# A change to a kernel

A Trainium2 kernel in raw Bass. Each change is traced through the code before it is run; then its result is given, and at the end why.

## The inputs

From the reference program:

~~~python
D_MODEL = 1024
BATCH = 1
SEQ = 256
DEPTH = 2
CHUNK = 64
MEM_LEN = 256
Q_BLOCK = 128
N_MIXERS = 2
DA_HEADS = 6
DA_HEAD_DIM = 64
DA_WIDTH = DA_HEADS * 2 * DA_HEAD_DIM
HG_HEADS = 6
HG_KEY_DIM = 128
HG_VAL_DIM = 128
HG_KEY_WIDTH = HG_HEADS * HG_KEY_DIM
HG_VAL_WIDTH = HG_HEADS * HG_VAL_DIM
MEM_HEADS = 4
MEM_HEAD_DIM = 64
MEM_WIDTH = MEM_HEADS * MEM_HEAD_DIM
MIX_WIDTH = DA_WIDTH + MEM_WIDTH
D_FF_DENSE = 2816
N_EXPERTS = 8
TOP_K = 2
D_FF_EXPERT = 3584
EPS = 1e-6
MASK_VALUE = -1e30
N_A = (DEPTH + 1) // 2
N_B = DEPTH // 2
F32 = jnp.float32
RET_HEADS = 4
RET_DK = 256
RET_DV = 512
RET_CHUNK = 128
MLA_HEADS = 8
MLA_NOPE = 128
MLA_ROPE = 64
MLA_V = 128
MLA_Q_RANK = 256
MLA_KV_RANK = 256
ATTN_Q_BLOCK = 128
MOBA_HEADS = 16
MOBA_DH = D_MODEL // MOBA_HEADS
MOBA_BLOCK = 256
MOBA_TOPK = 3
MOBA_Q_CHUNK = 32
ROPE_THETA = 10000.0
LN_EPS = 1e-5
RMS_EPS = 1e-6
NEG = -1e30
DN_ALPHA = (2.0 * DEPTH) ** 0.25
DN_BETA = (8.0 * DEPTH) ** -0.25
N_ODD = DEPTH // 2
def setup_inputs(seed=0):
    out = dict(first_inputs(seed))
    for name, value in second_inputs(seed + 1).items():
        if name != "x":
            out[name + "_2"] = value
    for name, value in third_inputs(seed + 2).items():
        if name != "x":
            out[name + "_3"] = value
    return out
def setup_inputs(seed=0):
    import zlib
    import numpy as np
    out = dict(_drawn_inputs(seed))
    spreads = {}
    factors = {'a_mem_norm': 8.0,
     'b_out_norm': 3.324,
     'b_mem_norm': 8.0,
     'q_norm_even_2': 8.0,
     'kv_norm_even_2': 8.0,
     'norm_post_3': 2.958,
     'mlstm_conv_b_3': 2.692}
    for name, (base, spread) in spreads.items():
        noise = np.random.default_rng([zlib.crc32(name.encode()), seed]).standard_normal(out[name].shape)
        drawn = base * np.exp(spread * noise) if base else spread * noise
        out[name] = __import__('jax').numpy.asarray(drawn.astype(out[name].dtype))
    for name, factor in factors.items():
        out[name] = (out[name] * factor).astype(out[name].dtype)
    return out
~~~

## The kernel

This version passes the check below. Parts that the changes do not touch are left out, as marked.

~~~python
from contextlib import ExitStack, contextmanager
import numpy as np
import concourse.bass as bass
from concourse import mybir
F32 = mybir.dt.float32
F32R = mybir.dt.float32r
I32 = mybir.dt.int32
U32 = mybir.dt.uint32
ACT = mybir.ActivationFunctionType
ALU = mybir.AluOpType
AX_X = mybir.AxisListType.X
ds = bass.ds
P = 128
S = 256
TT = S // P
D = 1024
DC = D // P
SLOTS = 3
# ... lines 19 to 43 left out
    for half in (64, 32, 16, 8, 4, 2, 1):
# ... lines 45 to 55 left out
    half = np.zeros((P, P))
# ... lines 57 to 69 left out
    c["slots"] = np.tile(np.arange(float(S)), (P, 1))
    return {k: np.ascontiguousarray(v.reshape(v.shape[0], -1), dtype=np.float32) for k, v in c.items()}
def column_table():
    rows, at = [], {}
    def add(key, name, offset, n):
        at[key] = sum(r[2] for r in rows)
# ... lines 76 to 98 left out
        self.eng, self.sem, self.n = eng, sem, 0
# ... lines 100 to 105 left out
        self.nc, self.block, self.stack, self.n = nc, block, stack, 0
    def sem(self, name):
        s = self.stack.enter_context(self.nc.semaphore(name, num=STAGE_SEMS[self.n]))
        self.n += 1
        return s
@contextmanager
def stage(k, name):
    nc = k.nc
    with ExitStack() as stack:
        with nc.Block(no_gpsimd_drain=True) as block:
            st = Stage(nc, block, stack)
            st.name = name
            yield st
        if st.n:
            nc.all_engine_barrier(sems_to_clear=range(STAGE_SEMS[0], STAGE_SEMS[0] + st.n))
def run(kind, w, c0, src, evict, on="act", count=1, width=512, nk=DC, k0=0, acc=1, n=S, tiles=TT,
        rows=P, loads=None, bias=None, pieces=None, source=None):
    half = nk // 2
# ... lines 124 to 131 left out
    r.source = source or (src if callable(src) else lambda p: src)
    r.kind, r.src, r.evict, r.on, r.count, r.width, r.nk = kind, src, evict, on, count, width, nk
    r.acc, r.n, r.tiles, r.rows, r.loads, r.bias = acc, n, tiles, rows, loads or whole, bias
    r.split = isinstance(src, tuple)
# ... lines 136 to 139 left out
    r.by_rows = r.split and kind == "T" and r.parts == 2
# ... lines 141 to 151 left out
        for kk in range(nk):
# ... lines 153 to 159 left out
class Stream:
    def __init__(self, k):
        self.k = k
        self.jobs = []
# ... lines 164 to 166 left out
        self.at = 0
# ... lines 168 to 177 left out
        m, per = Fields(), r.per_turn
# ... lines 179 to 184 left out
        m.bank, m.before = group % SLOTS, i + group // SLOTS
        m.halves = i * (per * r.parts) + (r.halves + j * r.parts)
# ... lines 187 to 214 left out
    def round_weights(self, act, m, halves=(0, 1)):
# ... lines 216 to 227 left out
    def rest_of_weights(self, dve, m, halves=(0, 1)):
        k = self.k
        for h in halves[0:m.r.parts]:
            dve.wait_ge(k.hi_ready, m.halves + (h + 1))
            b = h + 2 - m.r.parts
            src = m.r.part_view(k.ring[:, m.slot, :], m.j, h)
            k.nc.vector.tensor_tensor(self.part(k.w_lo, b, m), src, self.part(k.w_hi, b, m).bitcast(F32),
                                      ALU.subtract).then_inc(k.lo_ready, 1)
# ... lines 236 to 246 left out
    def begins_early(self, i):
        return 0 < i < len(self.jobs) and self.jobs[i][0].parts == 2 and self.jobs[i][0].kind != "routed"
    def open_stage(self, prepare):
        prepare(self.place(self.jobs[self.at][0], 0, 0), (1,) if self.begins_early(self.at) else (0, 1))
# ... lines 251 to 257 stand in the diff
        for step in side.get(1, ()):
            step()
        for n, r in enumerate(runs):
# ... lines 261 to 268 left out
            for p in range(trips * SLOTS, r.count):
                if p + 1 < r.count:
# ... lines 271 to 282 stand in the diff
            pe.wait_ge(k.panel_loaded[m.slot], (m.uses + 1) * 32)
        if begins and nonzero(m.before):
            pe.wait_ge(k.group_read[m.bank], m.before)
        src = r.source(m.p)
        nk, width = r.part_shape(m.j)
        for h in range(max(r.parts, 1)):
            if r.split:
                pe.wait_ge(k.lo_ready, m.halves + (h + 1))
# ... lines 291 to 296 left out
            for o in range(width // P if r.kind == "F" else r.tiles):
# ... lines 298 to 300 left out
                else:
                    at = 0 if r.by_rows else h * width
                    out = k.ps[0:r.rows, 2 * m.bank + o, at:at + width]
                first_row = h * nk if r.by_rows else 0
# ... lines 305 to 310 stand in the diff
                        if r.kind == "F":
# ... lines 312 to 317 left out
                if r.bias is not None and closes:
                    row = r.bias(m.p)[:, at:at + width]
                    last = nc.tensor.matmul(out, k.ones_row[0:1, 0:P], row, start=False, stop=True)
# ... lines 321 to 327 stand in the diff
            if r.on == which and m.j % r.acc == r.acc - 1:
                eng.wait_ge(k.panel_used, m.number + 1)
                q = m.p if r.acc == 1 else m.j // r.acc
                r.evict(nc, k.ps[:, 2 * m.bank:2 * m.bank + 2, :], q).then_inc(k.group_read[m.bank], 1)
# ... lines 332 to 337 stand in the diff
                for q in range(len(source)):
                    steps.setdefault("act", {}).setdefault(q, []).append(lambda q=q: high_parts(q))
# ... lines 340 to 342 left out
            def high_parts(q):
                values, high, _ = source[q]
                for i, at in quads(q):
                    if at.start < values.shape[1]:
                        nc.scalar.activation(high[:, at, :], values[:, at, :], ACT.Copy).then_inc(source_high, 1)
            def low_parts(q):
                values, high, low = source[q]
                for i, at in quads(q):
                    if at.start < values.shape[1]:
                        nc.vector.wait_ge(source_high, 2 * q + i + 1)
                        nc.vector.tensor_tensor(low[:, at, :], values[:, at, :], high[:, at, :].bitcast(F32),
                                                ALU.subtract).then_inc(self.source_split, 1)
            @st.block.sync
            def _(sp):
                for dst, src in extra:
                    sp.dma_start(dst, src).then_inc(extra_loaded, 16)
                self.ahead(sp)
                if extra:
                    sp.wait_ge(extra_loaded, 16 * len(extra))
# ... lines 362 to 373 stand in the diff
            def _(act):
                self.each_with_next(act, runs, lambda m, halves=(0, 1): self.round_weights(act, m, halves),
                                    lambda m: evict(act, m, "act"), steps.get("act", {}))
# ... lines 377 to 383 stand in the diff
                    for step in steps["pool"]:
                        step()
        self.at += 1
def to_features(dst, c0=0, func=ACT.Copy, chunks=4, bias=None, scale=1.0):
    def evict(nc, banks, p):
# ... lines 389 to 398 left out
def to_tokens(dst, f0=0, width=512):
    def evict(nc, banks, p):
        return nc.scalar.activation(dst[:, :, ds(p * 512 + f0, width)], banks[:, :, 0:width], ACT.Copy)
    return evict
def add_to_residual(x, alpha=None):
    def evict(nc, banks, p):
        at = x[:, :, ds(p * 512, 512)]
        if alpha is None:
            return nc.vector.tensor_tensor(at, at, banks[:, :, :], ALU.add)
        return nc.vector.scalar_tensor_tensor(at, at, alpha, banks[:, :, :], ALU.mult, ALU.add)
# ... lines 409 to 414 stand in the diff
        squares_summed, mean_ready = st.sem("squares_summed"), st.sem("mean_ready")
        root_ready, scaled = st.sem("root_ready"), st.sem("scaled")
        transposed, dve_order = st.sem("transposed"), st.sem("dve_order")
        high_ready = st.sem("high_ready")
        y = k.xn if gain is not None else x
        split = isinstance(out, tuple)
        high = out[0] if split else out
        def chunk(c):
            return k.ps[:, c // 2, (c % 2) * S:(c % 2 + 1) * S]
        if zeros is not None:
            @st.block.gpsimd
            def _(pool):
                nc.gpsimd.memset(zeros, 0.0)
        @st.block.scalar
        def _(act):
            if gain is not None:
                for t in range(TT):
                    squares = k.ps[:, 4 + 2 * t:6 + 2 * t, :].rearrange("p b n -> p (b n)")
                    last = nc.scalar.activation(squares, x[:, t, :], ACT.Square, accum_out=k.stat[:, t:t + 1])
                last.then_inc(squares_summed, 1)
                act.wait_ge(mean_ready, 1)
                nc.scalar.activation(k.stat[:, 4:6], k.stat[:, 2:4], ACT.Sqrt).then_inc(root_ready, 1)
            for c in range(DC):
# ... lines 438 to 440 left out
                else:
                    last = nc.scalar.activation(high[:, c, :], chunk(c), ACT.Identity, scale=gain(c),
                                                bias=shift(c) if shift else 0.0)
# ... lines 444 to 475 left out
        def _(pe):
            if gain is not None:
                pe.wait_ge(scaled, TT)
            for c in range(DC):
                for t in range(TT):
                    last = nc.tensor.transpose(k.ps[:, c // 2, (c % 2) * S + t * P:(c % 2) * S + (t + 1) * P],
                                               y[:, t, c * P:(c + 1) * P], k.ident[:, :])
                if c % 2:
                    last.then_inc(transposed, 1)
def feature_norm(k, name, x, heads, per, out, tmp, eps, pieces, center=False, gain=None, one_gain=None, shift=None,
                 gate=None):
# ... lines 487 to 490 left out
        root_ready, dve_order, scaled = st.sem("root_ready"), st.sem("dve_order"), st.sem("scaled")
# ... lines 492 to 594 left out
def unit(scores, values, scale=1.0, mask=None, causal=False, n=S, factor=None, floor=False):
    u = Fields()
    u.scores, u.values, u.scale, u.mask, u.n, u.factor, u.floor = scores, values, scale, mask, n, factor, floor
# ... lines 598 to 753 left out
def swiglu_run(w_gate_up, w_down, experts, ff):
    gu = ff // 256
    tiles = ff // P
    down = -(-tiles // 4)
    per = gu + down
# ... lines 759 to 762 left out
    def expert_loads(e, c):
# ... lines 764 to 766 left out
        f0, half = (c - gu) * 4, rows(c) // 2
# ... lines 768 to 775 left out
    r.kind, r.count, r.per_turn, r.acc, r.parts = "experts", experts * per, per, 1, 2
    r.expert_loads, r.part_view = expert_loads, part_view
    r.part_shape = lambda j: (DC, 256) if j % per < gu else (rows(j % per), 512)
    r.gu, r.tiles, r.experts, r.rows = gu, tiles, experts, rows
    return r
def modulation_sums(k, st, w, v):
# ... lines 782 to 791 left out
    def add(i):
# ... lines 793 to 803 left out
                nc.vector.wait_ge(order, i + 1)
# ... lines 805 to 811 stand in the diff
    assert r.experts == 1 or (per % SLOTS == 0 and gu % 2 == 0)
    def over_experts(eng, body):
        body(0)
        if r.experts > 1:
            with eng.Fori(1, r.experts - 1) as e:
                body(e)
            body(r.experts - 1)
    def later(e, c=0):
        return not isinstance(e, int) or e > 0 or c > 0
    def with_next(e, prepare, panel):
        last = isinstance(e, int) and e == r.experts - 1
        for c in range(per):
            if c + 1 < per or not last:
                prepare(stream.place(r, e, c + 1))
            else:
                stream.first_of_next(prepare)
# ... lines 828 to 836 stand in the diff
                sp.dma_start(dst, src).then_inc(extra_loaded, 16)
            stream.ahead(sp)
            if extra:
                sp.wait_ge(extra_loaded, 16 * len(extra))
        if beside:
            @st.block.gpsimd
            def _(pool):
                for i in range(24):
# ... lines 845 to 850 stand in the diff
                    for h in range(2):
                        pe.wait_ge(k.lo_ready, m.halves + (h + 1))
                        w_hi, w_lo = stream.part(k.w_hi, h, m), stream.part(k.w_lo, h, m)
                        if c < gu:
                            if h == 0 and later(e, c // 2):
                                pe.wait_ge(product_ready, e * gu + (c - 1))
# ... lines 857 to 862 stand in the diff
                                                                start=(kk == 0 and i == 0),
                                                                stop=(kk == DC - 1 and i == 2))
# ... lines 865 to 872 stand in the diff
                                for t in range(TT):
# ... lines 874 to 881 left out
        def _(act):
            def expert(e):
                def panel(c):
                    if c < gu:
                        act.wait_ge(k.panel_used, e * per + (r.first + c + 1))
                        if later(e, c // 2):
                            act.wait_ge(product_ready, e * gu + (c - 1))
# ... lines 889 to 896 stand in the diff
                def panel(c):
                    if c < gu:
                        tile = lambda t: t[:, 2 * c:2 * c + 2, :].rearrange("p f n -> p (f n)")
                        dve.wait_ge(silu_ready, e * gu + (c + 1))
                        if later(e, c // 2):
                            dve.wait_ge(hidden_ready, e * gu + (c - 1))
                        nc.vector.tensor_tensor(raw[:, c % 2, :], gated[:, c % 2, :], k.ps[:, 2 * (c % 2) + 1, :],
                                                ALU.mult).then_inc(product_ready, 1)
                        dve.wait_ge(product_ready, e * gu + (c + 1))
                        nc.vector.tensor_copy(tile(hidden[0]), raw[:, c % 2, :]).then_inc(hidden_high_ready, 1)
                        dve.wait_ge(hidden_high_ready, e * gu + (c + 1))
                        nc.vector.tensor_tensor(tile(hidden[1]), raw[:, c % 2, :], tile(hidden[0]).bitcast(F32),
                                                ALU.subtract).then_inc(hidden_ready, 1)
# ... lines 910 to 929 stand in the diff
RANK_TILES = [2 if S * 2 // (r + 1) > P else 1 for r in range(EXPERTS)]
# ... lines 931 to 933 left out
    r.kind, r.count, r.per_turn, r.acc, r.parts = "routed", EXPERTS * PANELS, PANELS, 1, 2
# ... lines 935 to 938 left out
def plan_routed(k, v):
# ... lines 940 to 942 left out
    v.hidden = {2: (pair("hidden_hi", 0, 28), pair("hidden_lo", 7168, 28)),
                1: (one_tile("hidden_one_hi", 0, 28), one_tile("hidden_one_lo", 3584, 28))}
# ... lines 945 to 947 left out
    half = lambda pair_: tuple(x.rearrange("p c (s n) -> p (c s) n", s=2)[:, 0:DC, :] for x in pair_)
# ... lines 949 to 953 left out
    v.gated = a(18432, 2, 512)
    v.gain_row = v.gated.rearrange("p c n -> p (c n)")
    v.one_hot, v.slots_of = a(19456, 2), pair("slots_of", 19968, 2)
    v.slot_numbers = a(20480, 1)[:, 0, :]
    v.grid = a(20736, 8, 8)
    v.rank_of = a(20800, 8, 8)
    v.chosen, v.place, v.at, v.share = (a(20864 + 16 * i, 2, 8) for i in range(4))
    v.counts, v.ranks, v.order_f = (a(20928 + 8 * i, 1, 8)[:, 0, :] for i in range(3))
def routed_experts(k, v, x, final_gain):
    nc, stream = k.nc, k.stream
    r = stream.jobs[stream.at][0]
    first = stream.place(r, 0, 0)
# ... lines 966 to 976 left out
    def high(g, h):
        b = buffer(g, h)
        return k.w_hi[:, b, :] if b < 2 else v.w_hi_more[b - 2]
    def low(g, h):
        b = buffer(g, h)
        return k.w_lo[:, b, :] if b < 2 else v.w_lo_more[b - 2]
    def raw(g, h):
        return k.ring[:, (r.first + g) % SLOTS, h * (SLOT // 2):(h + 1) * (SLOT // 2)]
    def buffer_free(eng, g, h):
        back = 2 if four(g - 2) else 1
        if h == 0:
            eng.wait_ge(k.first_half_used, r.pairs + g - back + 1)
        else:
            eng.wait_ge(k.panel_used, r.first + g - back + 1)
# ... lines 991 to 996 left out
        return [g + ahead_of(e)] if g + ahead_of(e) < panels else []
# ... lines 998 to 1004 stand in the diff
        transposed, hidden_high, hidden_ready = st.sem("transposed"), st.sem("hidden_high"), st.sem("hidden_ready")
        y_high, y_ready, returned, added = st.sem("y_high"), st.sem("y_ready"), st.sem("returned"), st.sem("added")
# ... lines 1007 to 1012 left out
        def _(sp):
            sp.wait_ge(order_ready, 1)
            for e in range(EXPERTS):
                expert = sp.value_load(k.order[0:1, e:e + 1], min_val=0, max_val=EXPERTS - 1)
                for c in range(PANELS):
                    g = e * PANELS + c
                    m = stream.place(r, e, c)
                    if g < SLOTS:
                        sp.wait_ge(k.panel_used, m.number - (SLOTS - 1))
                    else:
                        sp.wait_ge(k.lo_ready, r.halves + 2 * (g - SLOTS) + 2)
# ... lines 1024 to 1029 left out
            sp.wait_ge(picks_made, fills_before(EXPERTS))
            sp.dma_start(k.rows[:, 0, :], final_gain).then_inc(final_loaded, 16)
# ... lines 1032 to 1042 stand in the diff
                n = tiles(e) * P
                pe.wait_ge(one_hot_ready, e + 1)
                for i, (d0, d1) in enumerate(fills(e)):
# ... lines 1046 to 1053 left out
                    last.then_inc(picks_made, 1)
# ... lines 1055 to 1104 left out
            def down(e, c):
# ... lines 1106 to 1109 left out
                hidden = v.hidden[n]
                for h in range(2):
                    pe.wait_ge(k.lo_ready, r.halves + 2 * g + h + 1)
# ... lines 1113 to 1126 left out
            nc.tensor.matmul(k.ps[:, 0, 8:16], k.ones[:, :], v.chosen[:, 0, :], start=True, stop=False)
            nc.tensor.matmul(k.ps[:, 0, 8:16], k.upper[:, :], v.chosen[:, 1, :], start=False, stop=True)
# ... lines 1129 to 1135 stand in the diff
                for c in range(GATE_PANELS):
# ... lines 1137 to 1151 left out
        def _(act):
            def split(g, h):
# ... lines 1154 to 1342 left out
        def _(sp):
            for dst, src in pairs:
                sp.dma_start(dst, src).then_inc(loaded, 16)
            sp.wait_ge(loaded, 16 * len(pairs))
# ... lines 1347 to 1349 left out
        squares_summed, mean_ready = st.sem("squares_summed"), st.sem("mean_ready")
        root_ready, dve_order = st.sem("root_ready"), st.sem("dve_order")
        @st.block.scalar
        def _(act):
            for t in range(TT):
                squares = k.ps[:, 2 * t:2 * t + 2, :].rearrange("p b n -> p (b n)")
                last = nc.scalar.activation(squares, x[:, t, :], ACT.Square, accum_out=k.stat[:, t:t + 1])
            last.then_inc(squares_summed, 1)
            act.wait_ge(mean_ready, 1)
            nc.scalar.activation(k.stat[:, 4:6], k.stat[:, 2:4], ACT.Sqrt).then_inc(root_ready, 1)
# ... lines 1360 to 1384 left out
    v.levels, v.level_masks, v.decays = a(12288, 9, P), a(13440, 8, P), a(14464, 16, P)
# ... lines 1386 to 1392 left out
    v.cat_parts = (v.cat, k.pair_part("cat_hi", 4096, 8), k.pair_part("cat_lo", 2048, 8))
    s = k.stream
    runs = []
# ... lines 1396 to 1444 left out
        def _(sp):
            sp.dma_start(k.x[:, :, :], w["x"].rearrange("(t p) d -> p t d", p=P)).then_inc(loaded, 16)
            sp.dma_start(v.mem_tok, w["mem"].rearrange("(t p) d -> p t d", p=P)).then_inc(loaded, 16)
            for dst, name in small:
                sp.dma_start(dst[:, :], c[name]).then_inc(loaded, 16)
            k.stream.load_range(sp, 0, SLOTS)
            sp.wait_ge(loaded, 16 * (2 + len(small)))
        @st.block.scalar
        def _(act):
            act.wait_ge(zeroed, 1)
            for dst, src in pieces[0::2]:
                act.dma_start(dst, src).then_inc(rows_loaded, 16)
            for i, name in enumerate(("a_lam_q1", "a_lam_k1", "a_lam_q2", "a_lam_k2")):
                act.dma_start(lam[:, i, :], w[name].flatten().partition_broadcast(P)).then_inc(lam_loaded, 16)
            act.wait_ge(lam_sums, 1)
            nc.scalar.activation(k.small[:, 2:4], k.small[:, 0:2], ACT.Exp).then_inc(lam_exps, 1)
        @st.block.gpsimd
        def _(pool):
            pool.wait_ge(zeroed, 1)
            for dst, src in pieces[1::2]:
                pool.dma_start(dst, src).then_inc(more_rows_loaded, 16)
        @st.block.tensor
        def _(pe):
            pe.wait_ge(rows_loaded, 16 * len(pieces[0::2]))
            pe.wait_ge(more_rows_loaded, 16 * len(pieces[1::2]))
            pe.wait_ge(loaded, 16 * (2 + len(small)))
            for i in range(5):
                last = nc.tensor.transpose(k.ps[:, i // 4, (i % 4) * P:(i % 4 + 1) * P], v.rows[:, i, :], k.ident[:, :])
            last.then_inc(transposed, 1)
# ... lines 1474 to 1513 left out
        def _(act):
            o = Order(act, act_order)
            nc.scalar.activation(v.k_tok.rearrange("p t n -> p (t n)"), fz, ACT.Sigmoid,
                                 scale=-1.0).then_inc(keys_ready, 1)
            o(nc.scalar.activation(t1, fz, ACT.Abs))
            o(nc.scalar.activation(t1, t1, ACT.Exp, scale=-1.0))
            nc.scalar.activation(t1, t1, ACT.Ln, bias=1.0).then_inc(log_ready, 1)
# ... lines 1521 to 1536 left out
            o(nc.vector.tensor_tensor(ada, k.ps[:, 6, 0:24], k.cols[:, COL["shift"]:COL["shift"] + 24], ALU.add))
# ... lines 1538 to 1552 left out
        levels = v.levels.rearrange("p l t -> p (l t)")
# ... lines 1554 to 1646 left out
def block1(k, w, c, v):
    nc, s = k.nc, k.stream
# ... lines 1649 to 1657 stand in the diff
        for m in range(2):
# ... lines 1659 to 1662 left out
        groups.append((us, 0, P, v.cat[:, h, :], None))
    attention(k, "diff_attention", groups + memory_groups(k, v.qm, v.km[0], v.vm[0], v.cat), v.work)
# ... lines 1665 to 1686 stand in the diff
MLA_HEADS, MLA_NOPE, MLA_ROPE, MLA_V = 8, 128, 64, 128
# ... lines 1688 to 1696 left out
def plan_block2(k, w):
# ... lines 1698 to 1700 left out
    v.squares, v.cat, v.decay = a(0, 16), a(12288, 24), a(16384, 8)
    v.angle, v.turned, v.cos, v.sin = a(12288, 3), k.xn.rearrange("p t (c n) -> p (t c) n", n=S)[:, 0:4, :], a(18432, 3), a(19200, 3)
# ... lines 1703 to 1721 left out
    def split(w_, head, lo, hi, heads):
        return grouped_loads(w_, 2, heads, hi - lo, lambda rows, p: rows.rearrange("p (h c) -> p h c", c=head)[
            :, heads * p:heads * (p + 1), lo:hi])
    scale = (MLA_NOPE + MLA_ROPE) ** -0.5
# ... lines 1726 to 1731 left out
    hi, lo = k.pair_part("cat_even_hi", 0, 24), k.pair_part("cat_even_lo", 12288, 24)
    eight = lambda x, q: x[:, 8 * q:8 * q + 8, :]
    v.cat_parts = [(eight(v.cat, q), eight(hi, q), eight(lo, q)) for q in range(3)]
# ... lines 1735 to 1780 left out
def rotation(k, st, pieces, partner, cos, sin, turned, first, tables_ready=None):
    nc = k.nc
    j = cos.shape[1]
    runs = k.stream.jobs[k.stream.at]
    flat = [(r, p) for r in runs for p in range(r.count)]
    turned_ready, turned_used, rotated = st.sem("turned_ready"), st.sem("turned_used"), st.sem("rotated")
    def turn(i):
        x, panel = pieces[i]
        if panel is not None:
            m = k.stream.place(flat[panel][0], 0, flat[panel][1])
            nc.tensor.wait_ge(k.group_read[m.bank], m.before + 1)
        if i:
            nc.tensor.wait_ge(turned_used, i)
        for c in range(x.shape[1]):
            last = nc.tensor.matmul(k.ps[:, 6 + c // 2, (c % 2) * S:(c % 2 + 1) * S], partner[:, :],
                                    x[:, c, :], start=True, stop=True)
        last.then_inc(turned_ready, 1)
# ... lines 1798 to 1809 left out
        banks = k.ps[:, 6:8, :].rearrange("p b (h n) -> p (b h) n", h=2)[:, 0:n, :]
# ... lines 1811 to 1820 left out
    steps = rotation(k, st, pieces, k.pair_rot, v.cos[:, 0:2, :], v.sin[:, 0:2, :], v.turned, 6, tables_ready)
# ... lines 1822 to 1855 left out
        def _(dve):
            for h in range(RET_HEADS):
                dve.wait_ge(scores_ready, h + 1)
                if h >= 2:
                    dve.wait_ge(out_ready, h - 1)
                nc.vector.tensor_tensor(v.weights[:, 2 * (h % 2):2 * (h % 2) + 2, :],
                                        k.ps[:, h % 2, :].rearrange("p (b n) -> p b n", b=2),
                                        v.decay[:, 2 * h:2 * h + 2, :], ALU.mult).then_inc(decayed, 1)
        @st.block.scalar
        def _(act):
            for h in range(RET_HEADS):
                act.wait_ge(out_ready, h + 1)
                nc.scalar.activation(v.cat[:, 4 * h:4 * h + 4, :].rearrange("p c n -> p (c n)"),
                                     k.ps[:, 4 + 2 * (h % 2):6 + 2 * (h % 2), :].rearrange("p b n -> p (b n)"),
                                     ACT.Copy).then_inc(out_read, 1)
def layer_norm_rows(k, name, w_gain, w_bias, x, extra=()):
# ... lines 1872 to 1874 left out
        squares_summed, variance_ready, root_ready = (st.sem("squares_summed"), st.sem("variance_ready"),
                                                      st.sem("root_ready"))
        extra_loaded = st.sem("extra_loaded") if extra else None
        @st.block.sync
        def _(sp):
            for dst, src in extra:
                sp.dma_start(dst, src).then_inc(extra_loaded, 16)
            if extra:
                sp.wait_ge(extra_loaded, 16 * len(extra))
# ... lines 1884 to 1914 left out
def block2(k, w, c, v, extra=()):
# ... lines 1916 to 1946 left out
LSTM_HEADS, QK_CONV, CONF_K = 4, 4, 31
# ... lines 1948 to 1965 left out
    v.w2, v.hidden, v.hidden_tok = a(19904, 4, P), a(20416, 4, 2 * N_CMP), k.xn[:, 0:1, 0:512]
# ... lines 1967 to 1975 left out
    def T(c0, dst, row_, count=1, width=512):
# ... lines 1977 to 2000 left out
        def evict(nc, banks, p):
            at = v.mg[:, ds(p * 4 + b * 8, 4), :]
            return nc.vector.tensor_tensor(at, at, banks.rearrange("p b (h n) -> p (b h) n", h=2), ALU.mult)
# ... lines 2004 to 2018 left out
    steps, at = {}, 0
# ... lines 2020 to 2024 left out
def causal_conv(k, st, x_pad, out, taps, key, work, rounds, counts, bias=None, ready=None):
    n = out.shape[1]
    engine, sems = k.nc.vector, {}
# ... lines 2028 to 2031 left out
    for c, _, t1 in work:
# ... lines 2033 to 2153 left out
    nc, stream = k.nc, k.stream
    run_ = stream.jobs[stream.at][0]
# ... lines 2156 to 2158 left out
    steps, done = causal_conv(k, st, v.qk_pad, v.qk, QK_CONV, "conv", [(c, 0, QK_CONV) for c in range(16)], 4,
                              [(q, 11) for q in range(6, 12)], ready=ready)
# ... lines 2161 to 2166 left out
def conformer_conv(k, st, v, work, counts, ready=None):
# ... lines 2168 to 2170 left out
    nc, stream = k.nc, k.stream
# ... lines 2172 to 2179 left out
        at = slice(4 * p, 4 * p + 4)
        nc.vector.tensor_tensor(v.u_pad[:, at, CONF_K - 1:], v.ba[:, at, :], v.bb[:, at, :],
                                ALU.mult).then_inc(input_ready, 1)
    steps = conformer_conv(k, st, v, [(3, 0, CONF_K), (2, 0, CONF_K)], [(3, 13), (4, 17), (5, 14), (6, 18)],
                           ready=lambda engine, c: engine.wait_ge(input_ready, 2))
# ... lines 2185 to 2203 left out
        def _(act):
            act.dma_start(v.w2, w["nsa_cmp_w2_3"].rearrange("j (k p) c -> p (j k) c", p=P)).then_inc(loaded, 16)
            nc.scalar.activation(v.g3, v.g3, ACT.Sigmoid)
            act.wait_ge(loaded, 16)
# ... lines 2208 to 2210 left out
        ready, turned, hidden_ready = st.sem("ready"), st.sem("turned"), st.sem("hidden_ready")
# ... lines 2212 to 2230 left out
        def _(dve):
            dve.wait_ge(turned, 1)
            nc.vector.tensor_copy(v.hidden.rearrange("p c n -> p (c n)"),
                                  k.ps[:, 2, 0:8 * N_CMP]).then_inc(hidden_ready, 1)
            dve.wait_ge(ready, 1)
            nc.vector.tensor_copy(v.kc[:, 0, :], k.ps[:, 0, 0:2 * N_CMP])
            dve.wait_ge(ready, 2)
            nc.vector.tensor_copy(v.vc[0:N_CMP, :, :].rearrange("p g n -> p (g n)"), k.ps[0:N_CMP, 1, 0:2 * P])
def merge_steps(k, st, v):
    nc = k.nc
    added = st.sem("added")
# ... lines 2242 to 2251 left out
    steps = {2 * b + p + 2: [lambda b=b, p=p: add(b, p)] for b in (1, 2) for p in range(2)}
# ... lines 2253 to 2270 left out
        def _(dve):
            nc.vector.tensor_tensor(k.x, k.x, v.o_tok, ALU.add)
def block3(k, w, c, v):
# ... lines 2274 to 2283 left out
        k, st, v, [(c, 0, CONF_K) for c in (4, 5, 6, 7)],
# ... lines 2285 to 2289 left out
    feature_norm(k, "conformer_norm", v.u, 1, 8, v.yb, v.squares_b, 1e-5,
                 [((0, 1), (t * P, (t + 1) * P)) for t in range(TT)], center=True,
                 gain=lambda i: column(k, "conf_ln_g_3", i), shift=lambda i: column(k, "conf_ln_b_3", i), gate=v.bz)
# ... lines 2293 to 2305 left out
    s.stage("branches", side=lambda st: merge_steps(k, st, v), source=v.branches,
            extra=[(k.rows[:, 0, :], w["norm_post_3"].flatten().partition_broadcast(P))])
# ... lines 2308 to 2311 left out
def build(nc, w, c, out, parts=(1, 2, 3)):
    k = Fields()
    k.nc = nc
    def sb(name, shape, dt=F32):
        return nc.alloc_sbuf_tensor(name, shape, dt)
    k.ring = sb("ring", [P, SLOTS, SLOT])
    k.w_hi, k.w_lo = sb("w_hi", [P, 2, SLOT // 2], F32R), sb("w_lo", [P, 2, SLOT // 2], F32R)
    k.x, k.xn = sb("x_tokens", [P, TT, D])[:, :, :], sb("xn", [P, TT, D])[:, :, :]
# ... lines 2320 to 2328 left out
    k.ident, k.ones, k.upper = sb("ident", [P, P]), sb("ones", [P, P]), sb("upper", [P, P])
    k.pair_rot, k.half_rot = sb("pair_rot", [P, P]), sb("half_rot", [P, P])
    k.ones_n, k.causal, k.freq = sb("ones_n", [P, P]), sb("causal", [P, TT * S]), sb("freq", [P, 3])
# ... lines 2332 to 2337 stand in the diff
    k.eps = lambda e: k.eps_cols[:, 0:1] if e == 1e-6 else k.eps_cols[:, 1:2]
    k.lam_in = k.xn[:, 0, 0:256].rearrange("p (i n) -> p i n", i=4)
# ... lines 2340 to 2346 left out
    k.panel_loaded = [nc.alloc_semaphore(f"panel_loaded{i}") for i in range(SLOTS)]
    k.hi_ready, k.lo_ready = nc.alloc_semaphore("hi_ready"), nc.alloc_semaphore("lo_ready")
    k.first_half_used = nc.alloc_semaphore("first_half_used")
    k.group_read = [nc.alloc_semaphore(f"group_read{i}") for i in range(SLOTS)]
# ... lines 2351 to 2370 left out
        def _(sp):
            sp.dma_start(out.rearrange("(t p) d -> p t d", p=P), k.x).then_inc(stored, 16)
            sp.wait_ge(stored, 16)
# ... lines 2374 to 2406 left out
~~~

## The check

Each version is built for the chip and then run in the instruction-level simulator with its race detector on. The run must end, and the outputs must be finite and agree with the reference within bounds. A version can fail by a data race, a semaphore race, a deadlock, NaN or inf, wrong values, a read of memory that it has not written, or a refusal by the build. The simulator fills memory that was never written with NaN and refuses most reads of bytes that still belong to an earlier tile.

## Change 1, to the kernel above

~~~diff
--- before.py
+++ after.py
@@ -251,7 +251,7 @@
     def first_of_next(self, prepare):
         if self.begins_early(self.at + 1):
             prepare(self.place(self.jobs[self.at + 1][0], 0, 0), (0,))
-    def each_with_next(self, eng, runs, prepare, body, side):
+    def each_with_next(self, eng, runs, prepare, body, side, evict_first=False):
         for step in side.get(0, ()):
             step()
         self.open_stage(prepare)
@@ -271,12 +271,14 @@
                     prepare(self.place(r, 0, p + 1))
                 elif n + 1 < len(runs):
                     prepare(self.place(runs[n + 1], 0, 0))
-                else:
+                elif not evict_first:
                     self.first_of_next(prepare)
                 body(self.place(r, 0, p))
+                if evict_first and n + 1 == len(runs) and p + 1 == r.count:
+                    self.first_of_next(prepare)
                 for step in side.get(r.first - runs[0].first + p + 2, ()):
                     step()
-    def products(self, pe, m):
+    def products(self, pe, m, by_chunk=False):
         k, nc, r = self.k, self.k.nc, m.r
         begins, ends = m.j % r.acc == 0, m.j % r.acc == r.acc - 1
         if not r.split:
@@ -305,6 +307,8 @@
                 opens = begins and not (r.by_rows and h == 1)
                 closes = ends and not (r.by_rows and h == 0)
                 for c in range(nk):
+                    if by_chunk and h in (0, r.by_rows) and o == 0:
+                        pe.wait_ge(self.features_split, first_row + c + 1)
                     if r.pieces and m.j < 2 * r.acc and h in (0, r.by_rows) and o == 0 and (first_row + c) % 4 == 0:
                         pe.wait_ge(self.source_split, 2 * r.pieces(m.j) + min(first_row + c, 4) // 4 + 1)
                     for i, (w, x) in enumerate(passes):
@@ -321,7 +325,7 @@
             if h == 0 and r.parts == 2:
                 last.then_inc(k.first_half_used, 1)
         last.then_inc(k.panel_used, 1)
-    def stage(self, name, side=None, extra=(), source=()):
+    def stage(self, name, side=None, extra=(), source=(), features=None, norm=False):
         k, nc, runs = self.k, self.k.nc, self.jobs[self.at]
         def evict(eng, m, which):
             r = m.r
@@ -332,6 +336,13 @@
         with stage(k, name) as st:
             extra_loaded = st.sem("extra_loaded") if extra else None
             steps = side(st) if side else {}
+            if features:
+                first = self.place(runs[0], 0, 0).bank
+                banks = [2 * ((first + 1 + i // 2) % SLOTS) + i % 2 for i in range(4)]
+                turn, high, low, self.features_split = features_of(k, st, banks, *features)
+                for c in range(DC):
+                    steps.setdefault("act", {}).setdefault(0, []).append(lambda c=c: high(c))
+                    steps.setdefault("dve", {}).setdefault(0, []).append(lambda c=c: low(c))
             if source:
                 source_high = st.sem("source_high")
                 self.source_split = st.sem("source_split")
@@ -362,12 +373,17 @@
             @st.block.tensor
             def _(pe):
                 beside = steps.get("pe")
+                if features:
+                    for c in range(DC):
+                        turn(c)
                 for r in runs:
-                    if not beside:
+                    if not beside and not features:
                         self.each(pe, r, lambda m: self.products(pe, m))
                         continue
                     for p in range(r.count):
-                        self.products(pe, self.place(r, 0, p))
+                        self.products(pe, self.place(r, 0, p), by_chunk=features and r is runs[0] and p == 0)
+                        if not beside:
+                            continue
                         for step in beside.get(r.first - runs[0].first + p + 2, ()):
                             step()
             @st.block.scalar
@@ -377,7 +393,7 @@
             @st.block.vector
             def _(dve):
                 self.each_with_next(dve, runs, lambda m, halves=(0, 1): self.rest_of_weights(dve, m, halves),
-                                    lambda m: evict(dve, m, "dve"), steps.get("dve", {}))
+                                    lambda m: evict(dve, m, "dve"), steps.get("dve", {}), evict_first=norm)
             if "pool" in steps:
                 @st.block.gpsimd
                 def _(pool):
@@ -409,6 +425,74 @@
     return evict
 def column(k, key, c=0):
     return k.cols[:, COL[key] + c:COL[key] + c + 1]
+def features_of(k, st, banks, x, out, gain, shift=None):
+    nc = k.nc
+    turned, high_ready, split = st.sem("turned"), st.sem("high_ready"), st.sem("features_split")
+    def chunk(c):
+        return k.ps[:, banks[c // 2], (c % 2) * S:(c % 2 + 1) * S]
+    def turn(c):
+        for t in range(TT):
+            last = nc.tensor.matmul(chunk(c)[:, t * P:(t + 1) * P], x[:, t, c * P:(c + 1) * P], k.diag[:, t, :],
+                                    start=True, stop=True)
+        last.then_inc(turned, 1)
+    def high(c):
+        nc.scalar.wait_ge(turned, c + 1)
+        nc.scalar.activation(out[0][:, c, :], chunk(c), ACT.Identity, scale=gain(c),
+                             bias=shift(c) if shift else 0.0).then_inc(high_ready, 1)
+    def low(c):
+        nc.vector.wait_ge(high_ready, c + 1)
+        hi = out[0][:, c, :].bitcast(F32)
+        nc.vector.scalar_tensor_tensor(out[1][:, c, :], chunk(c), gain(c), hi, ALU.mult,
+                                       ALU.subtract).then_inc(split, 1)
+    return turn, high, low, split
+def scales_of(k, st, eps=1e-6):
+    nc = k.nc
+    squares_summed, half_ready, root_ready = st.sem("squares_summed"), st.sem("half_ready"), st.sem("root_ready")
+    scale_ready = st.sem("scale_ready")
+    def squares(half, x, junk):
+        if half:
+            nc.scalar.wait_ge(squares_summed, 1)
+        for t in range(TT):
+            last = nc.scalar.activation(junk(t), x[:, t, half * 512:(half + 1) * 512], ACT.Square,
+                                        accum_out=k.stat[:, 2 * half + t:2 * half + t + 1])
+        last.then_inc(squares_summed, 1)
+    def first_half():
+        nc.vector.wait_ge(squares_summed, 1)
+        nc.vector.tensor_scalar(k.stat[:, 4:6], k.stat[:, 0:2], 1.0 / D, eps, ALU.mult, ALU.add).then_inc(half_ready, 1)
+    def roots():
+        nc.scalar.wait_ge(squares_summed, 2)
+        nc.scalar.wait_ge(half_ready, 1)
+        for t in range(TT):
+            last = nc.scalar.activation(k.stat[:, 6 + t:7 + t], k.stat[:, 2 + t:3 + t], ACT.Sqrt, scale=1.0 / D,
+                                        bias=k.stat[:, 4 + t:5 + t])
+        last.then_inc(root_ready, 1)
+    def scales():
+        nc.vector.wait_ge(root_ready, 1)
+        nc.vector.reciprocal(k.stat[:, 6:8], k.stat[:, 6:8]).then_inc(scale_ready, 1)
+        nc.vector.wait_ge(scale_ready, 1)
+        for t in range(TT):
+            nc.vector.tensor_scalar(k.diag[:, t, :], k.ident[:, :], k.stat[:, 6 + t:7 + t], None, ALU.mult)
+    return squares, first_half, roots, scales
+def residual_scales(k, st):
+    squares, first_half, roots, scales = scales_of(k, st)
+    run_ = k.stream.jobs[k.stream.at][0]
+    junk = lambda t: k.ps[:, 6 + t, :]
+    def added(half):
+        m = k.stream.place(run_, 0, half)
+        k.nc.scalar.wait_ge(k.group_read[m.bank], m.before + 1)
+        squares(half, k.x, junk)
+    return {"act": {2: [lambda: added(0)], 3: [lambda: added(1), roots]}, "dve": {2: [first_half], 3: [scales]}}
+def input_scales(k, st):
+    squares, first_half, roots, scales = scales_of(k, st)
+    junk = lambda t: k.ps[:, 6 + t, :]
+    return {"act": {3: [lambda: squares(0, k.x, junk), lambda: squares(1, k.x, junk)], 4: [roots]},
+            "dve": {3: [first_half], 4: [scales]}}
+def scaled_tokens(k, st, x, gain_row):
+    def scale():
+        for t in range(TT):
+            k.nc.vector.scalar_tensor_tensor(k.xn[:, t, :], x[:, t, :], k.stat[:, 6 + t:7 + t], gain_row, ALU.mult,
+                                             ALU.mult)
+    return {"dve": {1: [scale]}}
 def normed_features(k, name, x, out, gain=None, shift=None, eps=1e-6, second=None, zeros=None):
     nc = k.nc
     with stage(k, name) as st:
@@ -805,7 +889,7 @@
         last.then_inc(used, 1)
         nc.vector.wait_ge(used, i + 1)
     return request, add
-def swiglu(k, name, x, h_in, hidden, gated, raw, weight=None, extra=(), beside=None):
+def swiglu(k, name, x, h_in, hidden, gated, raw, weight=None, extra=(), beside=None, features=None):
     nc, stream = k.nc, k.stream
     r = stream.jobs[stream.at][0]
     gu, per = r.gu, r.per_turn
@@ -828,9 +912,12 @@
             panel(c)
     with stage(k, name) as st:
         silu_ready, product_ready, hidden_ready = st.sem("silu_ready"), st.sem("product_ready"), st.sem("hidden_ready")
-        hidden_high_ready, y_added = st.sem("hidden_high_ready"), st.sem("y_added")
+        hidden_high_ready = st.sem("hidden_high_ready")
         extra_loaded = st.sem("extra_loaded") if extra else None
         request, add = beside(st) if beside else (None, None)
+        turn, high, low, features_split = features_of(k, st, (4, 5, 6, 7), *features)
+        squares, first_half, roots, scales = scales_of(k, st)
+        x_added = st.sem("x_added")
         @st.block.sync
         def _(sp):
             for dst, src in extra:
@@ -845,6 +932,8 @@
                     request(i)
         @st.block.tensor
         def _(pe):
+            for c in range(DC):
+                turn(c)
             def expert(e):
                 for c in range(per):
                     m = stream.place(r, e, c)
@@ -857,6 +946,8 @@
                             passes = ((w_hi, h_in[0]), (w_hi, h_in[1]), (w_lo, h_in[0]))
                             for f in range(2):
                                 for kk in range(DC):
+                                    if c == 0 and h == 0 and f == 0:
+                                        pe.wait_ge(features_split, kk + 1)
                                     for i, (w, src) in enumerate(passes):
                                         last = nc.tensor.matmul(k.ps[:, 2 * (c % 2) + h, f * S:(f + 1) * S],
                                                                 w[:, kk, f * P:(f + 1) * P], src[:, kk, :],
@@ -865,8 +956,6 @@
                         else:
                             f0, rows = (c - gu) * 4, r.rows(c)
                             if h == 0:
-                                if c == gu and later(e):
-                                    pe.wait_ge(y_added, e)
                                 pe.wait_ge(hidden_ready, e * gu + (f0 + rows) // 2)
                             passes = ((hidden[0], w_hi), (hidden[0], w_lo), (hidden[1], w_hi))
                             for f in range(rows):
@@ -889,8 +978,14 @@
                         nc.scalar.activation(gated[:, c % 2, :], k.ps[:, 2 * (c % 2), :],
                                              ACT.Silu).then_inc(silu_ready, 1)
                 with_next(e, lambda m, halves=(0, 1): stream.round_weights(act, m, halves), panel)
+            for c in range(DC):
+                high(c)
             stream.open_stage(lambda m, halves: stream.round_weights(act, m, halves))
             over_experts(act, expert)
+            for half in range(2):
+                act.wait_ge(x_added, half + 1)
+                squares(half, x, lambda t: k.ps[:, 2 * half + t, :])
+            roots()
         @st.block.vector
         def _(dve):
             def expert(e):
@@ -910,20 +1005,22 @@
                     if beside and 1 <= c <= 12:
                         add(2 * c - 2)
                         add(2 * c - 1)
-                with_next(e, lambda m, halves=(0, 1): stream.rest_of_weights(dve, m, halves), panel)
+                for c in range(per):
+                    if c + 1 < per:
+                        stream.rest_of_weights(dve, stream.place(r, e, c + 1))
+                    panel(c)
                 dve.wait_ge(k.panel_used, e * per + (r.first + per))
-                if later(e):
-                    dve.wait_ge(y_added, e)
-                for t in range(TT):
-                    xt = x[:, t, :].rearrange("p (h n) -> p h n", h=2)
-                    y = k.ps[:, 4 + 2 * t:6 + 2 * t, :]
-                    if weight is None:
-                        last = nc.vector.tensor_tensor(xt, xt, y, ALU.add)
-                    else:
-                        last = nc.vector.scalar_tensor_tensor(xt, y, weight[:, t, ds(e, 1)], xt, ALU.mult, ALU.add)
-                last.then_inc(y_added, 1)
+                for half in range(2):
+                    at = x[:, :, half * 512:(half + 1) * 512]
+                    y = k.ps[:, 4:8, :].rearrange("p (t h) n -> p t h n", t=TT)[:, :, half, :]
+                    nc.vector.tensor_tensor(at, at, y, ALU.add).then_inc(x_added, 1)
+                first_half()
+            for c in range(DC):
+                low(c)
             stream.open_stage(lambda m, halves: stream.rest_of_weights(dve, m, halves))
-            over_experts(dve, expert)
+            expert(0)
+            stream.first_of_next(lambda m, halves: stream.rest_of_weights(dve, m, halves))
+            scales()
     stream.at += 1
 EXPERTS, GATE_PANELS, DOWN_PANELS = 8, 14, 7
 PANELS = GATE_PANELS + DOWN_PANELS
@@ -998,7 +1095,7 @@
     with stage(k, "experts") as st:
         dve_order, exp_ready, exps_done = st.sem("dve_order"), st.sem("exp_ready"), st.sem("exps_done")
         chosen_ready, places_ready, order_ready = st.sem("chosen_ready"), st.sem("places_ready"), st.sem("order_ready")
-        tokens_scaled, one_hot_ready, picks_made = st.sem("tokens_scaled"), st.sem("one_hot_ready"), st.sem("picks_made")
+        one_hot_ready, picks_made = st.sem("one_hot_ready"), st.sem("picks_made")
         picked_high, picked_ready = st.sem("picked_high"), st.sem("picked_ready")
         turned, slots_ready = st.sem("turned"), st.sem("slots_ready")
         silu_ready, product_ready = st.sem("silu_ready"), st.sem("product_ready")
@@ -1032,11 +1129,6 @@
             nxt = stream.starts[stream.at + 1]
             stream.load_range(sp, nxt, min(nxt + SLOTS, len(stream.flat)))
             sp.wait_ge(final_loaded, 16)
-        @st.block.gpsimd
-        def _(pool):
-            for t in range(TT):
-                last = nc.gpsimd.tensor_tensor(k.xn[:, t, :], k.xn[:, t, :], v.gain_row, ALU.mult)
-            last.then_inc(tokens_scaled, 1)
         @st.block.tensor
         def _(pe):
             def pick(e):
@@ -1129,7 +1221,6 @@
             nc.tensor.matmul(k.ps[:, 0, 16:24], k.ones[:, :], v.chosen[:, 0, :], start=True, stop=False)
             nc.tensor.matmul(k.ps[:, 0, 16:24], k.ones[:, :], v.chosen[:, 1, :], start=False,
                              stop=True).then_inc(places_ready, 1)
-            pe.wait_ge(tokens_scaled, 1)
             pick(0)
             for e in range(EXPERTS):
                 pe.wait_ge(picked_ready, fills_before(e + 1))
@@ -1649,9 +1740,9 @@
     normed_features(k, "mem_norms", v.mem_tok, v.mem_pairs[0], lambda i: column(k, "a_mem_norm", i),
                     second=(v.mem_pairs[1], lambda i: column(k, "b_mem_norm", i)))
     s.stage("mem_kv", extra=[(v.alibi.rearrange("p c n -> p (c n)"), c["alibi"]),
-                             (k.c_cols[:, 0:8], w["c_3"].flatten().rearrange("(k p) -> p k", p=P))])
-    normed_features(k, "norm_mix_a", k.x, k.h, lambda i: column(k, "a_norm_mix", i))
-    s.stage("in_a")
+                             (k.c_cols[:, 0:8], w["c_3"].flatten().rearrange("(k p) -> p k", p=P))],
+            side=lambda st: input_scales(k, st))
+    s.stage("in_a", features=(k.x, k.h, lambda i: column(k, "a_norm_mix", i)))
     groups = []
     for h in range(HEADS1):
         us = []
@@ -1665,22 +1756,21 @@
     head_pairs = [((h, h + 2), WHOLE) for h in range(0, HEADS1, 2)]
     feature_norm(k, "subln", v.cat[:, 0:6, :], 6, 1, v.cat[:, 0:6, :], v.tmp, 1e-6, head_pairs,
                  one_gain=column(k, "a_subln"))
-    s.stage("out_a", source=[v.cat_parts])
-    normed_features(k, "dense_norm", k.x, k.h, lambda i: column(k, "dense_norm", i))
+    s.stage("out_a", source=[v.cat_parts], side=lambda st: residual_scales(k, st), norm=True)
     swiglu(k, "dense", k.x, k.h, v.dense_hidden, v.dense_gated, v.dense_raw,
-           beside=lambda st: modulation_sums(k, st, w, v))
-    normed_features(k, "norm_mix_b", k.x, k.h, lambda i: column(k, "b_norm_mix", i))
-    s.stage("in_b", extra=[(v.levels.rearrange("p c n -> p (c n)"), c["levels"]),
+           beside=lambda st: modulation_sums(k, st, w, v),
+           features=(k.x, k.h, lambda i: column(k, "dense_norm", i)))
+    s.stage("in_b", features=(k.x, k.h, lambda i: column(k, "b_norm_mix", i)), extra=[(v.levels.rearrange("p c n -> p (c n)"), c["levels"]),
                            (v.level_masks.rearrange("p c n -> p (c n)"), c["level_masks"])])
     hgrn_gates(k, v)
     hgrn_attention(k, v)
     attention(k, "memory_attention_b", memory_groups(k, v.qm_b, v.km[1], v.vm[1], v.cat), v.work_b)
     feature_norm(k, "out_norm_b", v.cat[:, 0:6, :], 6, 1, v.cat[:, 0:6, :], v.tmp_b, 1e-6, head_pairs,
                  one_gain=column(k, "b_out_norm"), gate=v.g)
-    s.stage("out_b", source=[v.cat_parts])
-    normed_features(k, "moe_norm", k.x, k.h, lambda i: column(k, "moe_norm", i))
-    s.stage("router", extra=[(v.gain_row, w["moe_norm"].partition_broadcast(P)),
-                             (v.slot_numbers, c["slots"])])
+    s.stage("out_b", source=[v.cat_parts], side=lambda st: residual_scales(k, st), norm=True,
+            extra=[(v.gain_row, w["moe_norm"].partition_broadcast(P))])
+    s.stage("router", features=(k.x, k.h, lambda i: column(k, "moe_norm", i)),
+            side=lambda st: scaled_tokens(k, st, k.x, v.gain_row), extra=[(v.slot_numbers, c["slots"])])
     routed_experts(k, v, k.x, w["final_norm"].flatten().partition_broadcast(P))
     final_norm(k, k.x, k.rows[:, 0, :], k.x)
 RET_HEADS, RET_DV = 4, 512
@@ -2332,6 +2422,7 @@
     k.cmp_mask, k.experts = sb("cmp_mask", [P, TT * 15]), sb("experts", [P, 8])[:, :]
     k.cols, k.rows = sb("cols", [P, 640]), k.xn
     k.norm_row = k.xn.rearrange("p t n -> p (t n)")
+    k.diag = sb("diag", [P, TT, P])[:, :, :]
     k.stat, k.soft = sb("stat", [P, 8]), sb("soft", [P, 2, 8])[:, :, :]
     k.small, k.small_u = sb("small", [P, 64]), sb("small_u", [P, 16], U32)
     k.eps_cols, k.ones_row, k.neg_lam = sb("eps_cols", [P, 2]), sb("ones_row", [1, P]), sb("neg_lam", [P, TT])
~~~

### Trace

1. The hunks in order.
- `each_with_next`: new `evict_first`, which moves `first_of_next` behind the last body.
- `products`: `by_chunk` waits on `features_split`.
- `stage`: `features` adds `turn` (PE), `high` (ACT) and `low` (DVE) over four PSUM banks; the PE loop is unrolled; `norm` sets `evict_first`.
- New helpers: `features_of` (sems turned, high_ready, features_split), `scales_of` (four sems, `k.stat`, `k.diag`), `residual_scales`, `input_scales`, `scaled_tokens` (writes `k.xn`).
- `swiglu`: features in banks 4..7, `y_added` removed, `x_added` added, squares in banks 0..3.
- `routed_experts`: the Pool scaling and `tokens_scaled` removed.
- `block1`: four `normed_features` calls removed; `gain_row` loaded in out_b.
- `build`: `k.diag`, 2*128*4 = 1 KiB per partition.

2. `evict_first` in out_a, two residual panels of 512. DVE at p=0: lows of panel 1, evict 0, step 2 `first_half` waiting squares_summed 1. ACT at p=0: highs of panel 1, then `added(0)`, waiting `group_read` at `m.before + 1`, which evict 0 supplies. At p=1 ACT rounds the next stage's first half, then `added(1)` and `roots`; DVE evicts 1, computes the early lows, then `scales`. Could ACT wait for something behind DVE's wait? Its early rounding needs PE's use of panel 1, whose lows DVE finished before `first_half`. No cycle appears.

3. `scales_of`. Squares write stat columns 0,1, then 2,3. DVE makes 4,5 = sum/D + eps; Sqrt gives columns 6,7 from scale 1/D of 2,3 with bias 4,5, so both halves and eps enter once. The reciprocal waits `root_ready`, and the diagonal writes wait `scale_ready`. The second half's rewrite of the junk banks waits squares_summed 1. Junk banks 6,7 lie outside the groups' banks 2*bank+o, 0..5. `k.diag` is written by DVE from `k.ident` and read in the next stage, behind the block end. These close.

4. `features` in `stage`: banks for first=0 are 2,3,4,5. Can panel 1 overwrite group 1 before the features are read? PE issues panel 1 after panel 0, which waits `features_split` up to 8; each `low(c)` follows `high(c)` through `high_ready`, so both readers have finished. `by_chunk` waits first_row + c + 1 on the first pass over the chunks, and later passes inherit it. This closes.

5. `swiglu`. PE turns 8 chunks into banks 4..7. The down products write 4..7 after `hidden_ready`, which DVE raises after all its lows, and the first panel waited for all eight splits. The view "p (t h) n" with [:, :, half, :] gives banks 4+half and 6+half, matching the former 4+2t layout. `x_added` 1 and 2 gate the squares halves, whose junk is banks 0,1 then 2,3; the gate products there finished before `panel_used`, and DVE's reads of banks 1 and 3 precede `x_added` on its queue. The removed `y_added` waits mattered only for `later(e)`, and the dense run has one expert. This closes.

6. Removed Pool scaling. `k.xn` is now x * stat[6+t] * gain_row, written by DVE in the router stage, and `pick(0)` reads it in the next stage, after the barrier. `gain_row` arrives through out_b's `extra`, which SP waits for before that stage ends. Its bytes 18432..19455 (in words of the arena) now load while `cat` is live; the placement of `v.cat` is in left-out lines, so that stays open without a finding.

7. Operands. `turn` has lhsT = x[:, t, 128 columns], rhs = diag[:, t, :], and output [128,128] fp32 in PSUM: features by tokens, scaled. `low` has one PSUM input, one SBUF input and a [P,1] scalar. `high` is an ACT read of PSUM with a pointer scale. Each engine may reach these memories.

8. Now the bank of each chunk: `return k.ps[:, banks[c // 2], (c % 2) * S:(c % 2 + 1) * S]`. Chunks 0 and 1 share banks[0], columns 0..255 and 256..511; 2 and 3 share banks[1]; 6 and 7 share banks[3]. `turn` ends with `last.then_inc(turned, 1)` for every chunk. The old `normed_features` had `if c % 2:` before `last.then_inc(transposed, 1)`, once per full bank.

9. Is anything ordering PE's second chunk of a bank against the read of the first? PE runs `for c in range(DC): turn(c)` with no wait inside. First trip: turn(0) completes, turned = 1, and turn(1) issues at once into the same bank, all 128 partitions. ACT passes `wait_ge(turned, 1)` and starts reading the bank's columns 0..255. Middle trip: turned = 5 releases high(4) on banks[2] while turn(5) writes banks[2]. Last: turned = 7 releases high(6) while turn(7) writes banks[3]. The Trainium skill (PSUM) says a TensorE write and a ScalarE access in one bank and quadrant at once collide, even at disjoint columns, and that semaphores must guard by bank, not address. Nothing printed orders these two.

10. The readers too: `low(c)` waits only `high_ready` c+1. For c=0, DVE reads banks[0] while ACT, once turned is 2, starts high(1) on the same bank. The same page counts ScalarE read against VectorE read as a collision. Whether the old stage had this pair is in left-out lines; the PE write against the ACT read is new in any case, and occurs at each of the four users: in_a, dense, in_b, router.

11. Weighing. Semaphore counts, scale arithmetic, group reuse and cross-stage order close. The placement of `gain_row` is open. The fault met first is in in_a: turn(1) writes a bank that high(0) is released to read, unordered on every schedule. A detector working by byte would miss it, since the columns are disjoint; one working by bank would report it. The forecast is a PSUM bank conflict.

Verdict before the run: it fails with a data race (chance of passing: 36 in 100).

### Result

The version failed with a data race.

~~~text
PsumBankConflict: PSUM bank conflict (core 0): Activation READ(ps) and the earlier PE WRITE(ps) both use PSUM bank 4, partitions 0-31, and nothing orders them: the earlier instruction is PE instruction #217 and engine Activation is only synchronized with PE instructions through #215.
Prior Instruction I-689 :  PE Matmult out=[dt.float32@ps_set+2432:[[4096, 128], [1, 128]]] in=[dt.float32@diag_set+128:[[256, 128], [1, 128]], dt.float32@x_tokens_set+1152:[[2048, 128], [1, 128]]] start_tensor_calc=True stop_tensor_calc=True tile_size=(128, 128) tile_position=(0, 0)  update:S[turned]++1
Current Instruction I-1166 : ACT Activation wait:S[turned]>=1 out=[dt.float32r@h_hi_set:[[2048, 128], [1, 256]]] in=[dt.float32@ps_set+2048:[[4096, 128], [1, 256]], 0, dt.float32@cols_set:[[640, 128], [1, 1]], 0] func=ActivationFunctionType.Identity  update:S[high_ready]++1
~~~

## Trying a fix

Steps 8 to 10 found this. The PE write at `ps_set+2432` is bank 4, column 384: `turn(1)`, t=1. The Activation read at `ps_set+2048` is `high(0)`, released by `turned>=1`. A repair can count full banks, and keep `low` off a bank until both its `high` reads finish.

~~~diff
--- before.py
+++ after.py
@@ -435,11 +435,12 @@
             last = nc.tensor.matmul(chunk(c)[:, t * P:(t + 1) * P], x[:, t, c * P:(c + 1) * P], k.diag[:, t, :],
                                     start=True, stop=True)
-        last.then_inc(turned, 1)
+        if c % 2:
+            last.then_inc(turned, 1)
     def high(c):
-        nc.scalar.wait_ge(turned, c + 1)
+        nc.scalar.wait_ge(turned, c // 2 + 1)
         nc.scalar.activation(out[0][:, c, :], chunk(c), ACT.Identity, scale=gain(c),
                              bias=shift(c) if shift else 0.0).then_inc(high_ready, 1)
     def low(c):
-        nc.vector.wait_ge(high_ready, c + 1)
+        nc.vector.wait_ge(high_ready, 2 * (c // 2) + 2)
         hi = out[0][:, c, :].bitcast(F32)
         nc.vector.scalar_tensor_tensor(out[1][:, c, :], chunk(c), gain(c), hi, ALU.mult,
~~~

`turned` now reaches 4, one count per bank after both chunks, so no `high` meets a PE write in its bank. `low` waits for 2, 4, 6 or 8 of `high_ready`, which also parts the two readers. ACT needs no DVE result to supply these counts, so no cycle appears, and `features_split` still reaches 8. All four users share the helper. What remains is a hidden second fault, chiefly where `gain_row` loads in out_b, since the layout of `v.cat` is left out. Chance of passing: 79 in 100.

The patched version passed the check.

The run confirms that the two edits together pass; the patched version was not run on a chip. They cure the fault: every `high` now follows both chunks' writes to its bank. Given up is the overlap between chunks of one bank, PE writing beside ACT, and ACT reading beside DVE. The rest of the change stays. The `low` wait was never tested alone, so its need in the check is unproven. `features_of` serves all four users, so no other place needs the edit.

## Why change 1 failed

The deciding rule is in the Trainium skill's page on PSUM: any two of TensorE, ScalarE and VectorE on one bank and quadrant at once collide, at disjoint columns too, and a colliding read mostly returns wrong data. On a chip the results would be at risk where the accesses overlap in time; it was not run there.

Before the change, `normed_features` raised `transposed` only under `if c % 2:`, on the last transpose of a bank's second chunk, so the count rose once both chunks were complete; the readers' waits on it are left out.

The trace in hindsight. The forecast was right, and by the true cause. Steps 8 and 9 decided it, and they hold.

Step 10 named a second fault, ACT's `high(1)` against DVE's `low(0)` in one bank. No run reported it; the second edit orders that pair, so the patched version does not have it.

Step 11 left open whether the checker works by byte or by bank; the message settles that for this pair, two different engines in PSUM, it is by bank. That the stage is in_a is likely, since it comes first, but not named: the dense stage also puts chunk 0 in bank 4. If it is in_a, `first` was 1 there, not the 0 that step 4 took as its case. Step 6 rested on left-out lines for `v.cat`; the patched version raised nothing there in the simulator.

To carry over. When chunks share a PSUM bank and quadrant, check that any two accesses to it by different engines are ordered, whichever goes first, whatever their columns, reads against reads included.
